# Ordering of the expert up-projection against the transposed token block in the MoE item pipeline (PE stream)

A Trainium2 kernel in raw Bass, reviewed for correctness before it was run.

## The reference

~~~python
import math
import jax, jax.numpy as jnp
from jax import lax
import numpy as np
D_MODEL = 1024
BATCH = 1
SEQ = 512
DEPTH = 1
GRID_W = 64
CTX_LEN = 256
RET_HEADS = 4
RET_DK = D_MODEL // RET_HEADS
RET_DV = 2 * D_MODEL // RET_HEADS
RET_CHUNK = 128
DIFF_DH = 64
DIFF_HEADS = D_MODEL // (2 * DIFF_DH)
DIFF_DV = 2 * DIFF_DH
Q_BLOCK = 128
N_EXPERTS = 32
TOP_K = 4
D_FF = D_MODEL
SWIGLU_LIMIT = 7.0
SWIGLU_ALPHA = 1.702
MOE_BLOCK = 128
ROPE_BASE = 10000.0
EPS = 1e-6
RET_QK_W = RET_HEADS * RET_DK
RET_V_W = RET_HEADS * RET_DV
DIFF_QK_W = DIFF_HEADS * 2 * DIFF_DH
DIFF_V_W = DIFF_HEADS * DIFF_DV
IN_SPLITS = (RET_QK_W, RET_QK_W, RET_V_W, RET_V_W, DIFF_QK_W, DIFF_QK_W, DIFF_V_W, D_MODEL, D_MODEL)
IN_COLS = sum(IN_SPLITS)
kernel_name = "hybrid_retention_diffattn_moe_dit_block"
def _rmsnorm(x, g):
    xf = x.astype(jnp.float32)
    y = xf * lax.rsqrt(jnp.mean(xf * xf, axis=-1, keepdims=True) + EPS)
    return (y * g.astype(jnp.float32)).astype(x.dtype)
def _modulate(h, shift, scale):
    return h * (1.0 + scale) + shift
def _rope_axis(x, pos):
    half = x.shape[-1] // 2
    inv = ROPE_BASE ** (-jnp.arange(half, dtype=jnp.float32) / half)
    ang = pos.astype(jnp.float32)[:, None] * inv[None, :]
    cos, sin = jnp.cos(ang), jnp.sin(ang)
    x1 = x[..., :half].astype(jnp.float32)
    x2 = x[..., half:].astype(jnp.float32)
    return jnp.concatenate([x1 * cos - x2 * sin, x1 * sin + x2 * cos], axis=-1).astype(x.dtype)
def _rope_2d(x, row, col):
    d2 = x.shape[-1] // 2
    return jnp.concatenate([_rope_axis(x[..., :d2], row), _rope_axis(x[..., d2:], col)], axis=-1)
def _project(h, w_in):
    p = h @ w_in
    return jnp.split(p, np.cumsum(IN_SPLITS)[:-1].tolist(), axis=-1)
def _ret_heads(t, d):
    b, l, _ = t.shape
    return t.reshape(b, l, RET_HEADS, d).transpose(0, 2, 1, 3).astype(jnp.float32)
def _retention_scan(q, k, v, log_gamma, s0):
    b, h, l, _ = q.shape
    dv = v.shape[-1]
    n = l // RET_CHUNK
    def chunks(t):
        return t.reshape(b, h, n, RET_CHUNK, t.shape[-1]).transpose(2, 0, 1, 3, 4)
    j = jnp.arange(RET_CHUNK, dtype=jnp.float32)
    diff = j[:, None] - j[None, :]
    lg = log_gamma.astype(jnp.float32)
    decay_in = jnp.where(diff >= 0, jnp.exp(lg[:, None, None] * jnp.maximum(diff, 0.0)), 0.0)
    q_decay = jnp.exp(lg[:, None] * (j + 1.0))[:, :, None]
    k_decay = jnp.exp(lg[:, None] * (RET_CHUNK - 1.0 - j))[:, :, None]
    chunk_decay = jnp.exp(lg * RET_CHUNK)[:, None, None]
    def step(s, qkv):
        qc, kc, vc = qkv
        inner = jnp.einsum('bhid,bhjd->bhij', qc, kc) * decay_in
        o = jnp.einsum('bhij,bhjv->bhiv', inner, vc) + jnp.einsum('bhid,bhdv->bhiv', qc * q_decay, s)
        s = chunk_decay * s + jnp.einsum('bhjd,bhjv->bhdv', kc * k_decay, vc)
        return s, o
    s_fin, o = lax.scan(step, s0, (chunks(q), chunks(k), chunks(v)))
    return o.transpose(1, 2, 0, 3, 4).reshape(b, h, l, dv), s_fin
def _retention_bidir(q, k, v, log_g_fwd, log_g_bwd, s0_fwd, s0_bwd):
    o_f, s_f = _retention_scan(q, k, v, log_g_fwd, s0_fwd)
    flip = lambda t: t[:, :, ::-1]
    o_b, s_b = _retention_scan(flip(q), flip(k), flip(v), log_g_bwd, s0_bwd)
    return o_f + flip(o_b), s_f, s_b
def _diff_qk(t, g, row, col):
    b, l, _ = t.shape
    t = _rmsnorm(t.reshape(b, l, DIFF_HEADS, 2, DIFF_DH), g).transpose(0, 2, 3, 1, 4)
    if row is not None:
        t = _rope_2d(t, row, col)
    return t[:, :, 0], t[:, :, 1]
def _diff_attend(q1, q2, k1, k2, v, lam):
    scale = DIFF_DH ** -0.5
    s1 = jnp.einsum('bhqd,bhkd->bhqk', q1, k1).astype(jnp.float32) * scale
    s2 = jnp.einsum('bhqd,bhkd->bhqk', q2, k2).astype(jnp.float32) * scale
    a = jax.nn.softmax(s1, axis=-1) - lam * jax.nn.softmax(s2, axis=-1)
    return jnp.einsum('bhqk,bhkv->bhqv', a.astype(v.dtype), v)
def _diff_attend_blocks(q1, q2, k1, k2, v, lam):
    b, h, l, dh = q1.shape
    nb = l // Q_BLOCK
    blk = lambda t: t.reshape(b, h, nb, Q_BLOCK, dh).transpose(2, 0, 1, 3, 4)
    o = lax.map(lambda qq: _diff_attend(qq[0], qq[1], k1, k2, v, lam), (blk(q1), blk(q2)))
    return o.transpose(1, 2, 0, 3, 4).reshape(b, h, l, v.shape[-1])
def _moe(h, router_w, router_b, w1, b1, w2, b2):
    b, l, d = h.shape
    xt = h.reshape(-1, d)
    t = xt.shape[0]
    logits = (xt @ router_w + router_b).astype(jnp.float32)
    top_val, top_idx = lax.top_k(logits, TOP_K)
    gate = jax.nn.softmax(top_val, axis=-1)
    p = t * TOP_K
    expert_flat = top_idx.reshape(-1)
    order = jnp.argsort(expert_flat)
    sorted_e = expert_flat[order]
    counts = jnp.bincount(expert_flat, length=N_EXPERTS)
    padded = (counts + MOE_BLOCK - 1) // MOE_BLOCK * MOE_BLOCK
    pad_end = jnp.cumsum(padded)
    pad_start = pad_end - padded
    cnt_start = jnp.cumsum(counts) - counts
    dest = pad_start[sorted_e] + jnp.arange(p, dtype=jnp.int32) - cnt_start[sorted_e]
    n_blocks = -(-p // MOE_BLOCK) + N_EXPERTS
    rows = n_blocks * MOE_BLOCK
    row_tok = jnp.full((rows,), t, dtype=jnp.int32).at[dest].set((order // TOP_K).astype(jnp.int32))
    row_gate = jnp.zeros((rows,), jnp.float32).at[dest].set(gate.reshape(-1)[order])
    block_e = jnp.minimum(jnp.searchsorted(pad_end, jnp.arange(n_blocks) * MOE_BLOCK, side='right'),
                          N_EXPERTS - 1)
    x_pad = jnp.concatenate([xt, jnp.zeros((1, d), xt.dtype)], axis=0)
    xb = x_pad[row_tok].reshape(n_blocks, MOE_BLOCK, d)
    def expert_block(args):
        xblk, e = args
        hh = xblk @ w1[e] + b1[e]
        glu = jnp.minimum(hh[:, :D_FF], SWIGLU_LIMIT)
        lin = jnp.clip(hh[:, D_FF:], -SWIGLU_LIMIT, SWIGLU_LIMIT)
        act = glu * jax.nn.sigmoid(SWIGLU_ALPHA * glu) * (lin + 1.0)
        return act @ w2[e] + b2[e]
    yb = lax.map(expert_block, (xb, block_e)).reshape(rows, d)
    y = jax.ops.segment_sum(yb * row_gate[:, None].astype(yb.dtype), row_tok, num_segments=t + 1)[:t]
    return y.reshape(b, l, d)
def _layer(x, ctx, c, c_ctx, row, col, layer_idx, need_ctx_out,
           norm1_g, norm2_g, w_mod, b_mod, w_in, ret_decay_logit, ret_norm_g,
           diff_q_norm_g, diff_k_norm_g, diff_lambda, diff_norm_g,
           w_br_ret, w_br_diff, w_out, router_w, router_b, exp_w1, exp_b1, exp_w2, exp_b2):
    b, l, d = x.shape
    mod_l = (jax.nn.silu(c) @ w_mod + b_mod)[:, None, :]
    mod_c = (jax.nn.silu(c_ctx) @ w_mod + b_mod)[None, None, :]
    sh_a, sc_a, g_a, sh_f, sc_f, g_f = jnp.split(mod_l, 6, axis=-1)
    csh_a, csc_a, cg_a, csh_f, csc_f, cg_f = jnp.split(mod_c, 6, axis=-1)
    hl = _modulate(_rmsnorm(x, norm1_g), sh_a, sc_a)
    hc = _modulate(_rmsnorm(ctx, norm1_g), csh_a, csc_a)
    rq, rk, rv, rg, dq, dk, dv, ga, gb = _project(hl, w_in)
    crq, crk, crv, crg, cdq, cdk, cdv, cga, cgb = _project(hc, w_in)
    log_g = jax.nn.log_sigmoid(ret_decay_logit.astype(jnp.float32))
    qs = RET_DK ** -0.5
    lq = _rope_2d(_ret_heads(rq, RET_DK) * qs, row, col)
    lk = _rope_2d(_ret_heads(rk, RET_DK), row, col)
    lv = _ret_heads(rv, RET_DV)
    cq = _ret_heads(crq, RET_DK) * qs
    ck = _ret_heads(crk, RET_DK)
    cv = _ret_heads(crv, RET_DV)
    s0 = jnp.zeros((b, RET_HEADS, RET_DK, RET_DV), jnp.float32)
    ret_c, s_f, s_b = _retention_bidir(cq, ck, cv, log_g[0], log_g[1], s0, s0)
    ret_l, _, _ = _retention_bidir(lq, lk, lv, log_g[0], log_g[1], s_f, s_b)
    def ret_branch(o, gate):
        y = _rmsnorm(o, ret_norm_g[:, None, :])
        y = y.transpose(0, 2, 1, 3).reshape(o.shape[0], o.shape[2], RET_V_W).astype(gate.dtype)
        return (y * jax.nn.silu(gate)) @ w_br_ret
    lambda_init = 0.8 - 0.6 * math.exp(-0.3 * layer_idx)
    lp = diff_lambda.astype(jnp.float32)
    lam = jnp.exp(jnp.sum(lp[0] * lp[1])) - jnp.exp(jnp.sum(lp[2] * lp[3])) + lambda_init
    lq1, lq2 = _diff_qk(dq, diff_q_norm_g, row, col)
    lk1, lk2 = _diff_qk(dk, diff_k_norm_g, row, col)
    cq1, cq2 = _diff_qk(cdq, diff_q_norm_g, None, None)
    ck1, ck2 = _diff_qk(cdk, diff_k_norm_g, None, None)
    lvd = dv.reshape(b, l, DIFF_HEADS, DIFF_DV).transpose(0, 2, 1, 3)
    cvd = cdv.reshape(b, ctx.shape[1], DIFF_HEADS, DIFF_DV).transpose(0, 2, 1, 3)
    k1_all = jnp.concatenate([ck1, lk1], axis=2)
    k2_all = jnp.concatenate([ck2, lk2], axis=2)
    v_all = jnp.concatenate([cvd, lvd], axis=2)
    diff_l = _diff_attend_blocks(lq1, lq2, k1_all, k2_all, v_all, lam)
    def diff_branch(o):
        y = _rmsnorm(o, diff_norm_g) * (1.0 - lambda_init)
        y = y.transpose(0, 2, 1, 3).reshape(o.shape[0], o.shape[2], DIFF_V_W)
        return y @ w_br_diff
    def merge(yr, yd, gate_r, gate_d):
        return (jax.nn.sigmoid(gate_r) * yr + jax.nn.sigmoid(gate_d) * yd) @ w_out
    x_new = x + g_a * merge(ret_branch(ret_l, rg), diff_branch(diff_l), ga, gb)
    x_new = x_new + g_f * _moe(_modulate(_rmsnorm(x_new, norm2_g), sh_f, sc_f),
                               router_w, router_b, exp_w1, exp_b1, exp_w2, exp_b2)
    if need_ctx_out:
        diff_c = _diff_attend(cq1, cq2, ck1, ck2, cvd, lam)
        ctx = ctx + cg_a * merge(ret_branch(ret_c, crg), diff_branch(diff_c), cga, cgb)
        ctx = ctx + cg_f * _moe(_modulate(_rmsnorm(ctx, norm2_g), csh_f, csc_f),
                                router_w, router_b, exp_w1, exp_b1, exp_w2, exp_b2)
    return x_new, ctx
def setup_inputs(seed: int = 0) -> dict:
    key = jax.random.key(seed)
    ks = jax.random.split(key, 32)
    f32 = jnp.float32
    nrm = lambda k, shape, s: jax.random.normal(k, shape, f32) * s
    decay_base = jnp.asarray(np.log(2.0 ** (5 + np.arange(RET_HEADS)) - 1.0), f32)
    return {
        "x": nrm(ks[0], (BATCH, SEQ, D_MODEL), 1.0),
        "c": nrm(ks[1], (BATCH, D_MODEL), 1.0),
        "ctx": nrm(ks[2], (BATCH, CTX_LEN, D_MODEL), 1.0),
        "c_ctx": nrm(ks[3], (D_MODEL,), 1.0),
        "norm1_g": 1.0 + nrm(ks[4], (DEPTH, D_MODEL), 0.1),
        "norm2_g": 1.0 + nrm(ks[5], (DEPTH, D_MODEL), 0.1),
        "w_mod": nrm(ks[6], (DEPTH, D_MODEL, 6 * D_MODEL), 0.5 * D_MODEL ** -0.5),
        "b_mod": nrm(ks[7], (DEPTH, 6 * D_MODEL), 0.02),
        "w_in": nrm(ks[8], (DEPTH, D_MODEL, IN_COLS), D_MODEL ** -0.5),
        "ret_decay_logit": decay_base[None, None, :] + nrm(ks[9], (DEPTH, 2, RET_HEADS), 0.1),
        "ret_norm_g": 1.0 + nrm(ks[10], (DEPTH, RET_HEADS, RET_DV), 0.1),
        "diff_q_norm_g": 1.0 + nrm(ks[11], (DEPTH, DIFF_DH), 0.1),
        "diff_k_norm_g": 1.0 + nrm(ks[12], (DEPTH, DIFF_DH), 0.1),
        "diff_lambda": nrm(ks[13], (DEPTH, 4, DIFF_DH), 0.1),
        "diff_norm_g": 1.0 + nrm(ks[14], (DEPTH, DIFF_DV), 0.1),
        "w_br_ret": nrm(ks[15], (DEPTH, RET_V_W, D_MODEL), RET_V_W ** -0.5),
        "w_br_diff": nrm(ks[16], (DEPTH, DIFF_V_W, D_MODEL), DIFF_V_W ** -0.5),
        "w_out": nrm(ks[17], (DEPTH, D_MODEL, D_MODEL), D_MODEL ** -0.5),
        "router_w": nrm(ks[18], (DEPTH, D_MODEL, N_EXPERTS), D_MODEL ** -0.5),
        "router_b": nrm(ks[19], (DEPTH, N_EXPERTS), 0.01),
        "exp_w1": nrm(ks[20], (DEPTH, N_EXPERTS, D_MODEL, 2 * D_FF), D_MODEL ** -0.5),
        "exp_b1": nrm(ks[21], (DEPTH, N_EXPERTS, 2 * D_FF), 0.02),
        "exp_w2": nrm(ks[22], (DEPTH, N_EXPERTS, D_FF, D_MODEL), D_FF ** -0.5),
        "exp_b2": nrm(ks[23], (DEPTH, N_EXPERTS, D_MODEL), 0.02),
    }
def reference(x, c, ctx, c_ctx, norm1_g, norm2_g, w_mod, b_mod, w_in, ret_decay_logit, ret_norm_g,
              diff_q_norm_g, diff_k_norm_g, diff_lambda, diff_norm_g, w_br_ret, w_br_diff, w_out,
              router_w, router_b, exp_w1, exp_b1, exp_w2, exp_b2):
    n_tok = x.shape[1]
    ROWS = n_tok // GRID_W
    row = jnp.repeat(jnp.arange(ROWS, dtype=jnp.int32), GRID_W)
    col = jnp.tile(jnp.arange(GRID_W, dtype=jnp.int32), ROWS)
    for i in range(DEPTH):
        x, ctx = _layer(x, ctx, c, c_ctx, row, col, i, i < DEPTH - 1,
                        norm1_g[i], norm2_g[i], w_mod[i], b_mod[i], w_in[i], ret_decay_logit[i], ret_norm_g[i],
                        diff_q_norm_g[i], diff_k_norm_g[i], diff_lambda[i], diff_norm_g[i],
                        w_br_ret[i], w_br_diff[i], w_out[i], router_w[i], router_b[i],
                        exp_w1[i], exp_b1[i], exp_w2[i], exp_b2[i])
    return x
_drawn_inputs = setup_inputs
def setup_inputs(seed=0):
    import zlib
    import numpy as np
    out = dict(_drawn_inputs(seed))
    spreads = {}
    factors = {'ret_norm_g': 3.147,
     'diff_q_norm_g': 5.822,
     'diff_k_norm_g': 6.012,
     'diff_lambda': 8.0,
     'diff_norm_g': 2.776,
     'router_b': 4.099,
     'exp_b1': 8.0,
     'exp_b2': 8.0}
    for name, (base, spread) in spreads.items():
        noise = np.random.default_rng([zlib.crc32(name.encode()), seed]).standard_normal(out[name].shape)
        drawn = base * np.exp(spread * noise) if base else spread * noise
        out[name] = __import__('jax').numpy.asarray(drawn.astype(out[name].dtype))
    for name, factor in factors.items():
        out[name] = (out[name] * factor).astype(out[name].dtype)
    return out
~~~

## The kernel before

This version failed with a data race:

~~~text
RaceCondition: Single-core race (core 0)
READ(yhi) without proper synchronization with prior op WRITE(yhi) which is Activation instruction #525, but this READ is only synchronized with Activation instructions through #524.
Prior Instruction I-3076 : ACT Activation wait:S[xt_turned]>=5 out=[dt.float32r@yhi_set:[[2048, 128], [128, 4], [1, 64]]] in=[dt.float32@ps_set:[[4096, 128], [1, 256]], 0, 1, 0] func=ActivationFunctionType.Copy  update:S[xt_hi]++1
Current Instruction I-13076 :  PE Matmult wait:S[e_lo]>=21 out=[dt.float32@ps_set+1024:[[4096, 128], [1, 512]]] in=[dt.float32r@hhi_set:[[6144, 128], [1, 512]], dt.float32r@yhi_set:[[2048, 128], [1, 128]]] start_tensor_calc=True stop_tensor_calc=False tile_size=(128, 128) tile_position=(0, 0) 
~~~

Parts that the change does not touch are left out, as marked.

~~~python
import math
from contextlib import ExitStack
import concourse.bass as bass
from concourse import mybir
F32 = mybir.dt.float32
F32R = mybir.dt.float32r
BF16 = mybir.dt.bfloat16
I32 = mybir.dt.int32
U32 = mybir.dt.uint32
ALU = mybir.AluOpType
ACT = mybir.ActivationFunctionType
AX = mybir.AxisListType
P = 128
D = 1024
KC = D // P
L = 512
LT = L // P
C = 256
CT = C // P
T = L + C
TT = T // P
COL = 512
KH = 4
NRAW = 2
RSLOTS = 4
NSPL = 2
ERAW = 6
ESPL = 6
AHEAD = 2
TURNED_AT, GIVE_AT = 5, 7
RET_HEADS = 4
DK = D // RET_HEADS
DV = 2 * D // RET_HEADS
GRID_W = 64
GRID_H = L // GRID_W
DH = 64
HG = 4
GROUPS = 2
N_EXPERTS = 32
TOP_K = 4
LIMIT = 7.0
ALPHA = 1.702
GLU_TOP = ALPHA * LIMIT / (1.0 + math.exp(-ALPHA * LIMIT))
EPS = 1e-6
LAMBDA_INIT = 0.2
H = P // 2
SLOTS_H = L // H
FULL, REST = divmod(L * TOP_K, (SLOTS_H - 1) * H + 1)
OVER = FULL * (SLOTS_H - 2) + max(0, (REST - 1) // H - 1)
MAX_BLOCKS = N_EXPERTS + OVER
ITEMS = MAX_BLOCKS + 2
WIDE = N_EXPERTS // 2
LAST = N_EXPERTS - 1
NEWS = OVER + 2
FIRST_LATE = N_EXPERTS - 2
# ... lines 56 to 59 left out
RQ, RK, RV, RG, DQ, DKK, DVV, GA, GB = 0, 1024, 2048, 4096, 6144, 7168, 8192, 9216, 10240
MOD_N = 8
MOD_SLOTS = 4
PLAIN = 4
MOD_COLS = (0, 2, 1, 3)
RET0 = 0
RET = (RET0, 0, 0)
HEAD_N = 8
PIECES = 4
PIECE_STEPS = KC + 2
DIFF0 = RET0 + HEAD_N * RET_HEADS
DIFF = (DIFF0, 0, 0)
Q_AT, GA_AT, K_AT, GB_AT = (-2, 10), 2, (6, 14), 18
V_AT, FILL_AT, BR_AT, NEXT_AT = ((K_AT[0] + d, K_AT[1] + d) for d in (2, 4, 6, 8))
# ... lines 74 to 77 left out
FIRST = 8
FIRST_DOWN, LAST_DOWN = (0, 1, 2), (3,)
C_ID = 0
C_TRI = C_ID + P
C_WIN = C_TRI + P
WIN = 2 * L - P
C_ROPE_R = C_WIN + WIN
C_ROPE_D = C_ROPE_R + 2 * GRID_H + 2 * GRID_W
C_IOTA = C_ROPE_D + LT * 2 * DH
C_TOK = C_IOTA + N_EXPERTS
C_THR = C_TOK + LT
C_CODE = C_THR + 1
C_EXP = C_CODE + 1
C_EYE3 = C_EXP + 1
N_CONST = C_EYE3 + N_EXPERTS
A_WORDS = 17920
A_XT, A_X, A_SQ, A_MOD, A_BMOD = 0, 6144, 12288, 13824, 15872
A_RAWQK = 0
A_QT, A_KT, A_V, A_GATE, A_DEC, A_TMP = 3072, 4096, 5632, 8704, 10752, 12288
A_ACC = A_WORDS - 4096
A_PROB = 0
A_AT = 3072
A_OY, A_DV, A_DQT, A_DKT = 4608, 5632, 8704, 10752
A_ACC2 = 0
A_XN = 4096
A_GFB, A_GAB, A_A2B, A_SH2B = 8192, 9216, 10240, 11264
A_H2T = 0
A_HT = 12288
A_BSRC = 2048
A_GAP = 13312
A_RT = 15872
A_EW = 10240
A_PICK, A_SLOTS = 14336, 15360
A_XG, A_Y, A_GS, A_TH, A_AC = 0, 1024, 14848, 3072, 9216
A_SPLIT = (A_XN, A_BSRC), (A_XN + 2048, A_RT)
MOD_A = 2 * D // COL
V_BANKS = (5, 6, 7, 0, 1, 2)
G_BANKS = (3, 4, 5, 6)
QK_BANKS = (1, 2, 3, 4)
# ... lines 117 to 120 left out
Q_BANKS = ((1, 2, 3, 4), (5, 6, 0, 7))
K_BANKS = ((5, 6, 7, 0, 1, 2), (5, 6, 7, 0, 1, 2))
TURN_BANKS = ((3, 4), (3, 4))
GA_BANKS = (5, 6, 7, 0, 1, 2, 3, 4)
GB_BANKS = (5, 6, 0, 7, 4, 5, 6, 7)
V_SEQ = ((3, 4, 5, 0, 1, 2), (3, 4, 5, 0, 1, 2))
DONE_HEAD = 10
DONE_HEADS = DONE_HEAD * RET_HEADS
PT_SLOTS = 4
QK_OUTS, ROPES = 8, 7
DONE_Q, DONE_K, DONE_V = ((DONE_HEADS + a, DONE_HEADS + b) for a, b in ((0, 13), (3, 16), (8, 21)))
DONE_OUT = DONE_HEADS + 26
OUT_PART = ((0, 1), (0, 0), (1, 0), (1, 1))
OUT_RAW = (2, 0, 1, 3)
# ... lines 135 to 138 left out
TURN_CUTS = ((0, COL), (COL, T))
# ... lines 140 to 173 left out
def build(nc, a, scratch):
    mod_d, h2_d, list_d, acc_d, accr_d = scratch
    ctx = ExitStack()
    with ctx:
        def sb(name, shape, dt=F32):
            return ctx.enter_context(nc.sbuf_tensor(name, shape, dt))
        def sem(name):
            return ctx.enter_context(nc.semaphore(name))
# ... lines 182 to 230 left out
        ps = ctx.enter_context(nc.psum_tensor("ps", [P, 8, 512], F32))
# ... lines 232 to 349 left out
        xt_hi = sem("xt_hi")
        xt_lo = sem("xt_lo")
        sel_ready = sem("sel_ready")
        sel_used = sem("sel_used")
# ... lines 354 to 635 left out
        def _(pool):
# ... lines 637 to 687 left out
            PD = LT + TT + LT
# ... lines 689 to 832 left out
        def _(act):
# ... lines 834 to 905 left out
            NQ, NU = LT + TT, LT * HG
# ... lines 907 to 1276 left out
        def _(dve):
            V = nc.vector
# ... lines 1279 to 1567 left out
            NQ, NU = LT + TT, LT * HG
# ... lines 1569 to 1859 left out
            E = N_EXPERTS
# ... lines 1861 to 1962 left out
            def x_low(n, half=False):
                m, to = (H, xthi[:, :, H:P]) if half else (P, xtlo)
                for q in range(2):
                    dve.wait_ge(xt_hi, n * 2 + q + 1)
                    V.tensor_tensor(to[:, 4 * q:4 * q + 4, :], ps[:, q, 0:4 * m].rearrange("p (c n) -> p c n", c=4),
                                    xthi[:, 4 * q:4 * q + 4, 0:m].bitcast(F32), ALU.subtract).then_inc(xt_lo, 1)
            gs, ac = F(A_GS, D), F(A_AC, D)
            def activate(i, between):
# ... lines 1971 to 2079 left out
        def _(pe):
# ... lines 2081 to 2314 left out
            NQ, NU = LT + TT, LT * HG
# ... lines 2316 to 2465 left out
                    last = pe.transpose(ps[:, n, c * P:(c + 1) * P], F(A_XN, LT, D)[:, t, k * P:(k + 1) * P], ident)
                last.then_inc(h2_turned, 1)
            def shift_product():
                pe.wait_ge(s_const, 16 * 11)
                pe.wait_ge(rw_loaded, 32)
                for k in range(KC):
                    last = mm(ps[:, 6, 0:N_EXPERTS], mcols[:, 1, k:k + 1].broadcast_to((P, P)), rw[:, k, :],
                              k == 0, k == KC - 1)
                last.then_inc(lg_done, 1)
            def logits(t, q):
                pe.wait_ge(h2_out, 2 * t + q + 1)
                for k in range(4 * q, 4 * q + 4):
                    last = mm(ps[:, 2 * t, 0:N_EXPERTS], F(A_H2T, 2, KC, P)[:, t % 2, k, :], rw[:, k, :],
                              k == 0, k == KC - 1)
                if q:
                    last.then_inc(lg_done, 1)
            def places(t):
                pe.wait_ge(m_ready, t + 1)
                o = ps[:, 2 * t, 64:64 + N_EXPERTS]
                if t:
                    mm(o, allone, earlier[:, t, :], True, False)
                mm(o, tri, mask3[:, t, 0:32], t == 0, True).then_inc(pos_done, 1)
            def keep_busy(n, bank=5):
                for _ in range(n):
                    mm(ps[:, bank, 0:2 * P], ident, cst[:, C_ID:C_ID + 2 * P], True, True)
            def first_rows(t):
                pe.wait_ge(pick_ready, t + 1)
                for e in range(2):
                    last = mm(ps[:, 1, 4 * e:4 * e + 4], pick[:, t, e, :], dense[:, t, 0:4], t == 0 and e == 0,
                              t == LT - 1 and e == 1, True)
                if t == LT - 1:
                    last.then_inc(route_step, 1)
            for t in range(2):
                for c in (1, 0):
                    out_part(t, c, 0)
            for t in range(2):
                for c in range(2):
                    out_part(t, c, 1)
            pe.wait_ge(gg_tanh, 2 * KC)
            pe.wait_ge(ones_made, 1)
            out_part(2, 0, 0)
            shift_product()
            turn_rows(0, 0)
            turn_rows(0, 1)
            out_part(2, 0, 1)
            pe.wait_ge(mod_vec, 3)
            logits(0, 0)
            logits(0, 1)
            out_part(2, 1, 0)
            turn_rows(1, 0)
            turn_rows(1, 1)
            out_part(2, 1, 1)
            logits(1, 0)
            logits(1, 1)
            out_part(3, 0, 0)
            places(0)
            turn_rows(2, 0)
            out_part(3, 0, 1)
            places(1)
            turn_rows(2, 1)
            out_part(3, 1, 0)
            logits(2, 0)
            logits(2, 1)
            turn_rows(3, 0)
            first_rows(0)
            out_part(3, 1, 1)
            first_rows(1)
            logits(3, 0)
            places(2)
            turn_rows(3, 1)
            keep_busy(2)
            logits(3, 1)
            keep_busy(3)
            first_rows(2)
            places(3)
            keep_busy(2)
            first_rows(3)
            E = N_EXPERTS
            pe.wait_ge(m_ready, LT)
            for t in range(LT):
                mm(ps[:, 3, E:2 * E], allone, mask3[:, t, :], t == 0, t == LT - 1)
            for t in range(LT):
                last = mm(ps[0:E, 3, 0:1], mask3[:, t, :], ones[:, 0:1], t == 0, t == LT - 1)
            last.then_inc(route_step, 1)
            keep_busy(1)
            pe.wait_ge(flag_ready, 1)
            expert, n_more, parts = cst[0:E, C_EXP:C_EXP + 1], small[0:E, 6:7], small[0:E, 10:11]
            at_rank, valid, part_no = (rank_rows[0:E, k, 0:m] for k, m in ((3, E), (4, NEWS), (5, NEWS)))
            mm(ps[0:1, 3, 3 * E:4 * E], expert, at_rank, True, True)
            mm(ps[0:E, 3, 2 * E:2 * E + 1], tri[0:E, 0:E], n_more, True, True).then_inc(route_step, 1)
            keep_busy(1)
            pe.wait_ge(flag_ready, 2)
            mm(ps[0:1, 3, 4 * E:4 * E + NEWS], expert, valid, True, False)
            mm(ps[0:1, 3, 4 * E:4 * E + NEWS], parts, part_no, False, True)
            mm(ps[0:1, 3, 5 * E:5 * E + NEWS], expert, valid, True, True)
            mm(ps[0:1, 3, 6 * E:6 * E + 1], n_more, ones[0:E, 0:1], True, True).then_inc(route_step, 1)
            xthi = yhi[:, 0:2, :].rearrange("p a (k n) -> p (a k) n", n=P)
            xtlo = yhi[:, 2:4, :].rearrange("p a (k n) -> p (a k) n", n=P)
            acthi = ylo[:, 0:2, :].rearrange("p a (k n) -> p (a k) n", n=P)
            actlo = ylo[:, 2:4, :].rearrange("p a (k n) -> p (a k) n", n=P)
            def hold():
                pe.sem_inc(tick, 1)
            def turn_x(half=False):
                m = H if half else P
                for q in range(2):
                    for c in range(4):
                        k = 4 * q + c
                        last = pe.transpose(ps[:, q, c * m:(c + 1) * m], F(A_XG, D)[0:m, k * P:(k + 1) * P],
                                            ident[0:m, 0:m])
                    last.then_inc(xt_turned, 1)
            def turn_act(i, half=False):
                m = H if half else P
                if isinstance(i, int) and i == 0:
                    keep_busy(4, act_bank(i, 0))
                pe.wait_ge(act_done, i + 1)
                for hf in range(2):
                    if not (isinstance(i, int) and i == 0):
                        pe.wait_ge(xt_lo, i * 2 + 3 + hf)
                    if half:
                        hold()
                    for c in range(4):
                        last = pe.transpose(ps[:, act_bank(i, hf), c * m:(c + 1) * m],
                                            F(A_AC, 2, COL)[0:m, hf, c * P:(c + 1) * P], ident[0:m, 0:m])
                    last.then_inc(act_turned, 1)
            def add_bias(one_hot, o, part, table, half):
                r = slice(part * H, part * H + H)
                m = H if half else P
                return mm(o[0:m, :], one_hot[r, 0:m], table[r], False, False, True)
            def up(i, half=False, between=None):
                pe.wait_ge(e_lo, chunk(i, 0) + 1)
                late = isinstance(i, int) and i == 0
                for kk in range(KC):
                    if kk:
                        pe.wait_ge(e_lo, chunk(i, kk) + 1)
                    if late and kk == KH:
                        pe.wait_ge(xt_lo, 2)
                        pe.wait_ge(bias_lo, 2)
                    for b in range(4):
                        o = ps[:, 2 + b, :]
                        cols = slice(b * COL, (b + 1) * COL)
                        wh, wl = e_whi[raw_slot(i, kk)][:, cols], e_wlo[raw_slot(i, kk)][:, cols]
                        mm(o, xthi[:, kk, :], wh, kk == 0, False)
                        last = mm(o, xthi[:, kk, :], wl, False, half and kk == KC - 1)
                        if not half:
                            last = mm(o, xtlo[:, kk, :], wh, False, kk == KC - 1)
                    last.then_inc(e_used, 1)
                    if kk == KH:
                        pe.wait_ge(sel_ready, i + 1)
                        hold()
                        for b in range(4):
                            last = add_bias(sel, ps[:, 2 + b, :], b // 2, bias[b % 2], half)
                        last.then_inc(sel_used, 1)
                    if between:
                        between(kk)
            def down_chunk(s, kk, o, c, half):
                q = kk % 2
                cols = slice(q * D + c * COL, q * D + (c + 1) * COL)
                wh, wl = e_whi[s][:, cols], e_wlo[s][:, cols]
                mm(o, acthi[:, kk, :], wh, kk == 0, False)
                last = mm(o, acthi[:, kk, :], wl, False, half and kk == KC - 1)
                if not half:
                    last = mm(o, actlo[:, kk, :], wh, False, kk == KC - 1)
                return last
            def down(i, at_i, half, chunks):
                if 0 in chunks:
                    pe.wait_ge(act_lo, i * 2 + 2)
                    pe.wait_ge(y_out, i + 1)
                    if isinstance(i, int) and i == 0:
                        pe.wait_ge(b2_lo, 1)
                for k in chunks:
                    j = FIRST + k
                    pe.wait_ge(e_lo, chunk(at_i, j) + 1)
                    for q in range(2):
                        for c in range(2):
                            last = down_chunk(raw_slot(at_i, j), 2 * k + q, ps[:, 6 + c, :], c, half)
                    last.then_inc(e_used, 1)
                    if k == 0:
                        pe.wait_ge(sel2_ready, i + 1)
                        hold()
                        for c in range(2):
                            last = add_bias(sel2, ps[:, 6 + c, :], c, bias2, half)
                        last.then_inc(sel2_used, 1)
            def add_low(o, low):
                return mm(o, fold[H:P, :], low, False, True, True)
            def fold_up(n):
                for c in range(2):
                    pe.wait_ge(up_low, n * 2 + c + 1)
                    for b in (2 * c, 2 * c + 1):
                        last = add_low(ps[:, 2 + b, :], low_bank[b])
                    last.then_inc(up_full, 1)
            def fold_y(n):
                pe.wait_ge(y_low, n)
                for c in range(2):
                    last = add_low(ps[:, 6 + c, :], low_bank[c])
                last.then_inc(y_full, 1)
            def item(i, half_b, half_a, half, half_n, n=None, n_b=None):
                if not (isinstance(i, int) and i == 1):
                    down(i - 2, i - 1, half_b, LAST_DOWN)
                    pe.wait_ge(glu_done, i)
                    pe.wait_ge(moe_step, i)
                def fold_before(kk):
                    if kk == 0 and not (isinstance(i, int) and i == 1):
                        turn_act(i - 1, half_a)
                    if half_b and kk == 2:
                        fold_y(n_b)
                up(i, half, fold_before)
                pe.wait_ge(gathered, i * 16 + 32)
                pe.wait_ge(act_lo, i * 2)
                if half_n:
                    hold()
                turn_x(half_n)
                down(i - 1, i, half_a, FIRST_DOWN[:1])
                if half:
                    fold_up(n)
                down(i - 1, i, half_a, FIRST_DOWN[1:])
            def item_at(i):
                item(i, *(narrow(i + d) for d in range(-2, 2)), nth(i), nth(i - 2) + 1 + WIDE)
            pe.wait_ge(route_ready, LT)
            pe.wait_ge(dense_ready, LT)
            pe.wait_ge(items_ready, 1)
            pe.wait_ge(items_ready, 2)
            keep_busy(3)
            pe.wait_ge(gathered, 16)
            turn_x()
            keep_busy(2)
            pe.wait_ge(xt_lo, 1)
            up(0)
            pe.wait_ge(gathered, 32)
            turn_x()
            turn_act(0)
            pe.wait_ge(xt_lo, 4)
            pe.sem_inc(y_full, WIDE)
            item_at(1)
            pe.wait_ge(ones_made, 7)
            item_at(2)
            with pe.Fori(1, WIDE - 2) as p:
                item(p * 2 + 1, False, True, False, True)
                item(p * 2 + 2, True, False, True, False, p, p + WIDE)
            for i in range(LAST - 2, LAST + 1):
                item_at(i)
            n_items = pe.value_load(count_i[0:1, 0:1], min_val=N_EXPERTS, max_val=MAX_BLOCKS)
            end = pe.value_load(count_i[0:1, 1:2], min_val=N_EXPERTS - 1, max_val=MAX_BLOCKS - 1)
            def last_down():
                down(end - 1, end, True, LAST_DOWN)
                turn_act(end, True)
                for k, c in ((0, 0), (0, 1), (1, 0), (1, 1), (2, 0), (3, 0), (2, 1), (3, 1)):
                    if c == 0:
                        if k % 2 == 0:
                            pe.wait_ge(act_lo, end * 2 + k // 2 + 1)
                        pe.wait_ge(e_lo, chunk(end + 1, k) + 1)
                    for q in range(2):
                        last = down_chunk(raw_slot(end + 1, k), 2 * k + q, ps[:, 2 + c, :], c, True)
                    if k == MOE_N - FIRST - 1:
                        last.then_inc(half_summed, 1)
                    if k == 0:
                        if c == 0:
                            pe.wait_ge(sel2_ready, end + 1)
                            hold()
                        add_bias(sel2, ps[:, 2 + c, :], c, bias2, True)
                    if (k, c) == (0, 1):
                        fold_y(end)
                    if (k, c) == (2, 1):
                        pe.wait_ge(half_low, 1)
                        add_low(ps[:, 2, :], low_bank[2]).then_inc(half_full, 1)
                pe.wait_ge(half_low, 2)
                add_low(ps[:, 3, :], low_bank[3]).then_inc(half_full, 1)
            extra_blocks(pe, n_items, lambda i: item(i, True, True, True, True, i - WIDE, i - 1), last_down)
_INS = {
    "x": (L, D), "c": (1, D), "ctx": (C, D), "c_ctx": (D,), "norm1_g": (1, D), "norm2_g": (1, D),
    "w_mod": (D, 6 * D), "b_mod": (1, 6 * D), "w_in": (D, 11 * D), "ret_decay_logit": (1, 8),
    "ret_norm_g": (RET_HEADS, DV), "diff_q_norm_g": (1, DH), "diff_k_norm_g": (1, DH),
    "diff_lambda": (1, 4 * DH), "diff_norm_g": (1, 2 * DH), "w_br_ret": (2 * D, D), "w_br_diff": (D, D),
    "w_out": (D, D), "router_w": (D, N_EXPERTS), "router_b": (1, N_EXPERTS),
    "exp_w1": (N_EXPERTS, D, 2 * D), "exp_b1": (N_EXPERTS, 2 * D),
    "exp_w2": (N_EXPERTS, D, D), "exp_b2": (N_EXPERTS, D),
}
def constants(np):
    c = np.zeros((P, N_CONST), np.float32)
    p = np.arange(P)
    c[:, C_ID:C_ID + P] = np.eye(P)
    c[:, C_TRI:C_TRI + P] = p[:, None] < p[None, :]
    c[:, C_WIN:C_WIN + WIN] = np.arange(WIN)[None, :] - (L - P) - p[:, None]
    def angles(half, pos):
        inv = np.float32(10000.0) ** (-np.arange(half, dtype=np.float32) / np.float32(half))
        return pos.astype(np.float32)[None, :] * inv.astype(np.float32)[:, None]
    sign = np.where(p < 64, 1.0, -1.0)[:, None]
    o = C_ROPE_R
    for n in (GRID_H, GRID_W):
        ang = angles(DK // 4, np.arange(n))[p % (DK // 4)].astype(np.float64)
        c[:, o:o + n] = np.cos(ang)
        c[:, o + n:o + 2 * n] = sign * np.sin(ang)
        o += 2 * n
    for t in range(LT):
        tok = t * P + p
        tab = np.zeros((P, 2, 2, 2, 16))
        for ax, pos in enumerate((tok // GRID_W, tok % GRID_W)):
            ang = angles(DH // 4, pos).T.astype(np.float64)
            for s in range(2):
                tab[:, 0, ax, s] = np.cos(ang)
                tab[:, 1, ax, s] = np.sin(ang) * (-1.0 if s == 0 else 1.0)
        c[:, C_ROPE_D + t * 2 * DH:C_ROPE_D + (t + 1) * 2 * DH] = tab.reshape(P, 2 * DH)
        c[:, C_TOK + t] = tok
    c[:, C_IOTA:C_IOTA + N_EXPERTS] = np.arange(N_EXPERTS)[None, :]
    c[:, C_THR] = P * (p // 32 + 1)
    c[:, C_CODE] = p + 32
    c[:, C_EXP] = p % 32
    c[:, C_EYE3:C_EYE3 + N_EXPERTS] = (p % 32)[:, None] == np.arange(32)[None, :]
    return c
def kernel(**inputs):
    import numpy as np
    import concourse.bacc as bacc
    from concourse.bass_utils import run_bass_kernel_spmd
    nc = bacc.Bacc("TRN2", target_bir_lowering=False, num_devices=1)
    arrays, aps = {}, {}
    for name, shape in _INS.items():
        arrays[f"in_{name}"] = np.ascontiguousarray(np.asarray(inputs[name]).reshape(shape))
        aps[name] = nc.dram_tensor(f"in_{name}", shape, F32, kind="ExternalInput").ap()
    arrays["in_consts"] = constants(np)
    aps["consts"] = nc.dram_tensor("in_consts", (P, N_CONST), F32, kind="ExternalInput").ap()
    aps["out"] = nc.dram_tensor("out_x", (L, D), F32, kind="ExternalOutput").ap()
    scratch = (
        nc.dram_tensor("mod_rows_d", (2, 6 * D), F32, kind="Internal").ap(),
        nc.dram_tensor("h2_d", (L + P, D), F32, kind="Internal").ap(),
        nc.dram_tensor("list_d", (L * N_EXPERTS, 2), I32, kind="Internal").ap(),
        nc.dram_tensor("acc_d", (L + P, D), F32, kind="Internal").ap(),
        nc.dram_tensor("accr_d", (P, 4096), F32, kind="Internal").ap(),
    )
    build(nc, aps, scratch)
    r = run_bass_kernel_spmd(nc, [arrays], core_ids=[0])
    return r.results[0]["out_x"].reshape(1, L, D)
~~~

## The change

Each MoE item from item 2 on runs the last down-projection chunk of the block two before, then its own up-projection. The transposition of the previous block's activations is slipped in after the first weight chunk, so that PE need not stand idle waiting for it. The change makes PE wait, before the up-projection begins, until both halves of this item's transposed tokens have been split into high and low parts in `xthi`/`xtlo`. That orders the first chunk's reads after ACT's and DVE's writes and leaves the activation transposes in their later place.

~~~diff
--- before.py
+++ after.py
@@ -2662,8 +2662,9 @@
                 if not (isinstance(i, int) and i == 1):
                     down(i - 2, i - 1, half_b, LAST_DOWN)
                     pe.wait_ge(glu_done, i)
                     pe.wait_ge(moe_step, i)
+                    pe.wait_ge(xt_lo, i * 2 + 2)
                 def fold_before(kk):
                     if kk == 0 and not (isinstance(i, int) and i == 1):
                         turn_act(i - 1, half_a)
                     if half_b and kk == 2:
~~~

## The check

The check is the build for the chip, then a run in the instruction-level simulator with its race detector on. The run must end, and the outputs must be finite and agree with the reference within bounds. The ways it can end:

A. it passes
B. a data race: two accesses to the same memory (SBUF, PSUM or DRAM) that nothing orders, a PSUM bank conflict among them
C. a semaphore race: a wait that different increments can meet, or an increment or clear that is not ordered with a wait and can change what the wait sees
D. deadlock or hang: instructions wait on each other for ever, whether the build finds the cycle, the simulator stops, or the run times out
E. NaN or inf turns up in an output or on the way
F. wrong values: finite, but they differ from the reference by more than the check allows
G. a read of memory that was never written or still holds another tile's data, or an access out of bounds
H. the build refuses the kernel: no space, an operand or instruction that the hardware rules do not allow, or a check of the builder such as low-precision accumulation
I. the chip stops the program with an error

## The review, before the run

**The reported race.** The failing Matmult waits for `e_lo>=21`. With 12 chunks per item after item 0's eight, chunk 20 is `chunk(2, 0)`, so this is `up(2)`, `kk == 0`, `b == 0`. It reads 128 columns of `xthi[:, 0, :]`. The writer waits for `xt_turned>=5`, so it is ACT's copy for item 2, q = 0, 64 columns wide. The only waits on `xt_lo` for that item sat in `turn_act(i - 1, half_a)`, which `fold_before` calls after chunk 0's matmuls.

**Is the number right?** `x_low(n)` adds two to `xt_lo` per item, so item n is complete at 2n+2. The new `pe.wait_ge(xt_lo, i * 2 + 2)` asks 6 for item 2, 8 for item 3, and p*4+4 and p*4+6 in the `Fori`. A narrow item keeps its low parts in `xthi[:, :, H:P]`, so waiting for DVE as well as ACT is needed. DVE takes `xt_hi` at n*2+q+1 before each subtract, so the wait covers ACT's writes by transitivity. `up(0)` already relies on the same chain through `pe.wait_ge(xt_lo, 1)`, and the run got past it.

**Item 1.** The wait is inside the branch that skips `i == 1`, but `pe.wait_ge(xt_lo, 4)` stands directly before `item_at(1)`. Covered.

**Can the earlier wait deadlock?**
- `turn_x` for item i is issued in item i-1, ahead of this wait.
- The wait follows `down(i - 2, i - 1, half_b, LAST_DOWN)`, so every chunk before `chunk(i, 0)` is consumed. If `ESPL = 6` is the number of split slots, as its name suggests, chunks up to `chunk(i, 5)` can be split without `up(i)`.
- A cycle would need `xt_hi(i)` or `x_low(i)` to follow something that waits for work inside `up(i)`, such as chunk 6's split. The race message shows ACT had written item 2's q = 0 before `up(2)` read it, so that half did not need chunk 0's use.
- `x_low` handles both halves in one loop. The ACT and DVE call sites are not shown, which leaves a small doubt.

**xthi rewritten.** Item i+1's `turn_x` comes after all of `up(i)` on PE, and ACT copies only after `xt_turned`. Safe.

**Banks 0 and 1.** Assuming the hidden `act_bank` gives these for items after 0, `turn_act` waits 2i+1 and 2i+2, so `x_low` has finished reading. The next `turn_x` waits for `act_lo >= i * 2`. Safe.

**acthi/actlo.** All of `down(i-2)` precedes `turn_act(i-1)`. The next reads wait for `act_lo >= 2i`. Safe.

**A_AC.** `turn_act(i-1)` still precedes the end of `up(i)`, on which the next activation should depend. Safe if DVE waits for the finished up-projection.

**Banks 2 to 5 (least trusted).** Chunk 0 overwrites them before `act_done` is awaited; `glu_done >= i` and `moe_step >= i` are there to protect them. If `moe_step` came before the last read of the linear half in banks 4 and 5, a race could appear at b = 2 or 3. The earlier run stopped at b = 0 and never tested that. The pair of waits looks chosen for this purpose, but their increments are in omitted code. The Trainium skill's PSUM page says engines sharing a bank and quadrant must be kept apart.

**Tail.** `extra_blocks` items get the same expression, with their `turn_x` already issued by the previous item. `last_down` runs no up-projection.

**Semaphores and numerics.** No increment is added. The only increments of `xt_lo` shown are DVE's, in order, so the wait has one meaning. Values and accumulation flags are unchanged. Transposes in separate banks do not disturb the open groups in banks 2 to 5.

Chances: A 0.79, B 0.10, C 0.01, D 0.05, E 0.01, F 0.02, G 0.01, H 0.01, I 0.00.

Forecast: A.

## The result

The version passed the check. It also gave the right result on a Trainium2 chip.

## Why

**What the earlier run shows.** The failing Matmult writes `ps_set+1024`, which is bank 2. It starts a group, reads the first 128 columns of `yhi`, and waits for `e_lo>=21`. In `up` that is `kk == 0`, `b == 0`, the read of `xthi[:, 0, :]`. The unordered write is ACT's Copy, which waits for `S[xt_turned]>=5`. Each `turn_x` adds two to that semaphore: one call stands before `up(0)`, one before `item_at(1)`, and the third is in item 1. Count 5 is therefore the first half, q = 0, of item 2's transposed tokens.

**Why the old order failed.** For item 2 the waits on `xt_lo` stood only in `turn_act`, at `pe.wait_ge(xt_lo, i * 2 + 3 + hf)`. `fold_before` calls it with i-1 after the matmuls of chunk 0. It therefore waits for 2i+1 and 2i+2, the right counts, but one chunk too late.

**Why the new line holds.** `x_low(n)` adds two to `xt_lo` per item, so item n is complete at 2n+2. `pe.wait_ge(xt_lo, i * 2 + 2)` asks exactly that: 6 for item 2, and p*4+4 and p*4+6 for the two items of a `Fori` trip. DVE waits for `xt_hi` before each subtract, so the one wait covers ACT's writes too. Item 1 skips the branch, but `pe.wait_ge(xt_lo, 4)` stands before `item_at(1)`, with only a `sem_inc` between them.

**Other waits that might have been written (not run).**
- With `i * 2` the wait is met by the previous item's parts, and the reported race stays.
- With a wait on `xt_hi` alone, item 2 would still race with DVE. Its low parts go into `xthi[:, :, H:P]`, and the matmul reads all 128 columns.
- With `i * 2 + 1`, chunk 0 would by count still be covered, since it reads only column block 0 and `turn_act` then waits for 2i+2. The count in the code is stricter than that chunk needs.

**No cycle.** In PE's order, `turn_x` for item i stands in item i-1, before the new wait. PE then waits at the new line for DVE's `x_low(i)`, which waits for ACT's copy, which waits for that earlier transpose. Nothing shown in this chain needs `up(i)`. The race message agrees for the first half, since ACT's write is listed as a prior operation of chunk 0's first read. The completed run settles the other half.

**Rewriting `xthi`.** The `turn_x` for item i+1 follows all of `up(i)` on PE, and ACT's copy waits for `xt_turned`. The Trainium skill's TensorE page says matmuls start and complete in program order, so the reads of `up(i)` are done by then.

**Banks 2 to 5.** From item 2 on, chunk 0 starts new groups there before `turn_act` awaits `act_done`. Of the waits shown, `pe.wait_ge(glu_done, i)` and `pe.wait_ge(moe_step, i)` look meant to hold it back; whether the `xt_lo` and `e_lo` waits also do so depends on omitted code. The earlier run stopped at bank 2 of item 2 and said nothing of that item's banks 3 to 5. The passing run, with the race detector on, reports no race there.

**What is not settled.** The increments of `glu_done` and `moe_step` are in omitted code, so which last read each one covers is not shown; the pass shows only that no race was found. The evidence does not say how many extra blocks this input used, so it does not show how far the `extra_blocks` path was exercised. Whether the stricter count or the earlier wait costs time is not shown.

## On a chip

This version also gave the right result on a Trainium2 chip, so for that run nothing stays open about its output. In general a simulator pass does not cover everything on silicon, and a chip run without an error does not rule out a collision: the Trainium skill's PSUM page says colliding readers near the edge of the overlap can get wrong data without any error being raised. One right run does not show every timing either.

## The review in hindsight

The forecast was right. The deciding step was counting the new wait against the producer: "`x_low(n)` adds two to `xt_lo` per item, so item n is complete at 2n+2", joined with the remark that DVE takes `xt_hi` first, so one wait covers both writers. The review also placed the failing read correctly, by `e_lo>=21` and `xt_turned>=5`, at chunk 0 of item 2.

The second step that mattered was the search for a cycle. It used the old race message as evidence that ACT's first half did not depend on chunk 0's use, and it left the second half as a stated doubt. The run closed that doubt.

It named banks 2 to 5 as the place of least trust, with the reason that the earlier run had stopped at b = 0. That was a fair weight, since the increments are in omitted code.

One small thing was passed over: 2i+1 would by count have served chunk 0, which reads only column block 0, and `turn_act` still waits for 2i+2 before chunk 1. This does not touch the verdict.

## What to carry to other kernels

When a helper that contains waits is moved later in an engine's stream, list every access, read or write, that those waits used to cover and check that each still follows one. Restore the order with a wait before the first such access, and count its value against the producer's increments per item; where two engines write the buffer, check that the last one itself waits for the other's increment before letting one wait stand for both, and otherwise wait on each. Then check that the producer's own inputs are issued before the new wait in the waiter's stream. A race report covers only the run up to its first failure, so accesses after it still have to be checked.
